# A change to a kernel

A Trainium2 kernel in raw Bass. Each change is traced through the code before it is run; then its result is given, and at the end why.

## The inputs

From the reference program:

~~~python
D_MODEL = 1024
BATCH = 1
SEQ = 128
DEPTH = 1
DEC_BATCH = 1
DEC_SEQ = 512
PAST_LEN = 128
GRID_W = 64
N_BRANCH = 4
BRANCH_WIDTH = D_MODEL // 4
FT_GROUPS = 4
FT_GROUP = BRANCH_WIDTH // FT_GROUPS
RW_HEAD = 64
RW_HEADS = BRANCH_WIDTH // RW_HEAD
RW_LORA_W = 32
RW_LORA_A = 32
RW_LORA_G = 64
RW_GN_EPS = 64e-5
GLA_HEADS = 4
GLA_DV = BRANCH_WIDTH // GLA_HEADS
GLA_DK = GLA_DV // 2
GLA_KEY_WIDTH = GLA_HEADS * GLA_DK
GLA_RANK = 16
GLA_TAU = 16.0
GLA_CHUNK = 64
CONV_W = 3
N_EXPERTS = 64
EXPERT_FF = 256
SHARED_FF = 256
TOP_K = 8
N_GROUPS = 8
TOPK_GROUPS = 4
ROUTED_SCALE = 2.5
MOE_BLOCK = 128
NORM_EPS = 1e-6
IN_SIZES = (BRANCH_WIDTH,
            BRANCH_WIDTH, BRANCH_WIDTH, BRANCH_WIDTH,
            2 * RW_LORA_W, 2 * RW_LORA_A, RW_LORA_G,
            GLA_KEY_WIDTH, GLA_KEY_WIDTH, BRANCH_WIDTH,
            2 * GLA_RANK, BRANCH_WIDTH,
            BRANCH_WIDTH, BRANCH_WIDTH, BRANCH_WIDTH,
            N_BRANCH * D_MODEL)
~~~

The reference program's inputs, by name, type and shape:

~~~text
x_prompt: float32 [1, 128, 1024]
x_sample: float32 [1, 512, 1024]
state_rwkv: float32 [1, 1, 2, 4, 64, 64]
state_gla: float32 [1, 1, 2, 4, 32, 64]
c: float32 [1, 1024]
c_ctx: float32 [1024]
w_mod: float32 [1, 1024, 6144]
b_mod: float32 [1, 6144]
g_norm_mix: float32 [1, 1024]
g_norm_ffn: float32 [1, 1024]
w_in: float32 [1, 1024, 6880]
rw_w0: float32 [1, 2, 256]
rw_w_up: float32 [1, 2, 32, 256]
rw_a0: float32 [1, 2, 256]
rw_a_up: float32 [1, 2, 32, 256]
rw_g_up: float32 [1, 64, 256]
rw_k_k: float32 [1, 256]
rw_k_a: float32 [1, 256]
rw_r_k: float32 [1, 4, 64]
rw_ln_w: float32 [1, 256]
rw_ln_b: float32 [1, 256]
gla_a_up: float32 [1, 2, 16, 128]
gla_a_b: float32 [1, 2, 128]
gla_norm: float32 [1, 256]
conv_w: float32 [1, 3, 256]
w_branch: float32 [1, 4, 256, 1024]
w_out: float32 [1, 1024, 1024]
w_router: float32 [1, 1024, 64]
b_router: float32 [1, 64]
we_gate: float32 [1, 64, 1024, 256]
we_up: float32 [1, 64, 1024, 256]
we_down: float32 [1, 64, 256, 1024]
ws_gate: float32 [1, 1024, 256]
ws_up: float32 [1, 1024, 256]
ws_down: float32 [1, 256, 1024]
g_final: float32 [1024]
~~~

## The kernel

This version passes the check below. Parts that the changes do not touch are left out, as marked.

~~~python
from contextlib import ExitStack
import numpy as np
import concourse.bass as bass
from concourse import mybir
F32, U32, I32 = mybir.dt.float32, mybir.dt.uint32, mybir.dt.int32
ALU = mybir.AluOpType
ACT = mybir.ActivationFunctionType
AX = mybir.AxisListType
P = 128
D = 1024
KD = D // P
T_LAT, T_CTX = 512, 128
T = T_LAT + T_CTX
# ... lines 14 to 23 left out
GA = 64
# ... lines 25 to 28 left out
(IDENT, HEADS, LT, GT, LE, GE, LEV_F, LEV_B) = (0, 1, 2, 3, 4, 5, 6, 13)
(ONES, GBLK, C_END) = (20, 21, 23)
CHUNK = P // 2
NQ = T // CHUNK
(IDENT64, LT64, GT64, LE64, GE64, LEV_F64, LEV_B64, N_MASK) = (0, 1, 2, 3, 4, 5, 11, 17)
class Chain:
    def __init__(self, eng, sem):
        self.eng, self.sem, self.base, self.k = eng, sem, 0, 0
    def link(self, ins):
        ins.then_inc(self.sem, 1)
        self.k += 1
        self.eng.wait_ge(self.sem, self.base + self.k)
    def laps(self, n, per):
        return _Laps(self, n, per)
# ... lines 43 to 62 left out
class Tools:
# ... lines 64 to 76 left out
    def sem(self, name):
        self.used.append(self.nc.alloc_semaphore(f"{self.stage}_{name}"))
        return self.used[-1]
    def sems(self, *names):
        return [self.sem(n) for n in names]
    def ring(self, name, n):
        return [self.sem(f"{name}{i}") for i in range(n)]
def norm_and_project(nc, m):
# ... lines 85 to 87 left out
    with Tools(nc, "norm_and_project") as a:
# ... lines 89 to 116 left out
        with nc.Block() as block:
            @block.sync
            def _(sp):
# ... lines 120 to 127 left out
                sp.dma_start(m.const[:, 0:P], m.constants[:, 0:P]).then_inc(ident_in, 16)
# ... lines 129 to 141 left out
                sp.dma_start(m.const[:, P:], m.constants[:, P:]).then_inc(const_in, 16)
# ... lines 143 to 363 left out
        for lo, hi in ((0, 512), (512, T)):
# ... lines 365 to 367 left out
def project_and_prepare(nc, m, r):
    C0 = -float(np.exp(-0.5))
    KK_AT, ZW, ZA, GATE_AT, BONUS_AT = (10, 0), ((10, 1), (12, 1)), ((11, 0), (13, 0)), (17, 0), (17, 1)
    with Tools(nc, "rwkv_prepare") as a:
# ... lines 372 to 387 left out
        with nc.Block() as block:
# ... lines 389 to 507 left out
            def _(pe):
                def low_rank(d, first):
                    at = first + 32 * d
# ... lines 511 to 555 left out
def rwkv_scan(nc, m, r):
    NL, C = len(LEVELS) - 2, CHUNK
# ... lines 558 to 563 left out
    with Tools(nc, "rwkv_scan") as a:
# ... lines 565 to 573 left out
        Snat, Sout, step = two("Snat", [P, 2, C]), two("Sout", [P, 2, C]), two("step", [P, 2, NQ])
        ps = [a.ps(f"ps_scan{d}", [P, 4, 512]) for d in range(2)]
        sem2 = lambda n: [a.sem(f"{n}_{d}") for d in range(2)]
# ... lines 577 to 593 left out
        with nc.Block() as block:
            @block.sync
            def _(sp):
                sp.dma_start(masks[:].rearrange("p n t -> p (n t)"), m.rwkv_masks).then_inc(masks_in, 16)
# ... lines 598 to 634 left out
            def _(pe):
                ident = lambda par: m.const[rows(par), C * par:C * par + C]
                def tokens(d, ap, q):
# ... lines 638 to 686 left out
                def turn(k):
                    src, dst, lo, hi = turns[k]
# ... lines 689 to 691 left out
                    for q in range(lo, hi):
                        for c in range(2):
                            for par in range(2):
                                at = (q - lo) * 2 * C + c * C
# ... lines 696 to 757 left out
                def turned_states(d, src, done):
                    for c in range(2):
                        for par in range(2):
                            mm = pe.matmul(ps[d][rows(par), 3, c * C:(c + 1) * C], src[d][rows(par), c], ident(par),
# ... lines 762 to 811 left out
            def _(act):
# ... lines 813 to 818 left out
                def copy_turn(k):
                    src, dst, lo, hi = turns[k]
                    d, b = banks_of_turn[k % 4]
                    act.wait_ge(turned, k + 1)
                    act.activation(dst[:, lo:hi, :], ps[d][:, b, 0:(hi - lo) * 2 * C].rearrange(
# ... lines 824 to 871 left out
            def _(dve):
                def gates(d, n):
                    i = min(chunk(d, n), chunk(d, n + 1))
                    return step[d][:, :, i:i + 1].to_broadcast([P, 2, C])
# ... lines 876 to 917 left out
                for d in range(2):
                    dve.tensor_mul(step[d][:, :, 0:NQ - 1], r.mid[d][:, :, 0:NQ - 1], r.mid[d][:, :, 1:NQ]
# ... lines 920 to 941 left out
def rwkv(nc, m):
    spare = lambda lo, n: m.proj[:, lo:lo + n, :].rearrange("p a t -> p (a t)")
# ... lines 944 to 963 left out
def gla_and_merge(nc, m):
# ... lines 965 to 969 left out
    cs = lambda n: m.const[:, n * P:(n + 1) * P]
# ... lines 971 to 978 left out
    with Tools(nc, "gla_and_merge") as a:
# ... lines 980 to 992 left out
        S = [late[:, 4 * T + d * BW:4 * T + (d + 1) * BW] for d in range(2)]
# ... lines 994 to 1009 left out
        w_in, ahead = a.ring("wm_in", 2), a.sem("out_ahead")
# ... lines 1011 to 1020 left out
        with nc.Block() as block:
            @block.sync
            def _(sp):
                for d in range(2):
                    lo = GA + 32 * d
                    sp.dma_start(up[lo:lo + 16, :], m.gla_a_up[0, d]).then_inc(up_in, 16)
                def tile(f):
                    n, i = TILES[f]
                    sp.wait_ge(done, f - 1)
                    sp.dma_start(w[:, f % 2, :], m.w_merge[i * NB + n]).then_inc(w_in[f % 2], 16)
                unused = m.y_dram[MIN_BLOCKS * P:, :].rearrange("(r p) d -> p r d", p=P)
                def define(r, n):
                    sp.dma_start(unused[:, r:r + n, :], m.const[:, 0:D].unsqueeze(1).to_broadcast([P, n, D])
                                 ).then_inc(rows_defined, 16)
                to_define, step, at = MAX_BLOCKS - MIN_BLOCKS, 6, 0
                for f in range(2, NF):
                    tile(f)
                    if f >= 4 and f not in range(DENSE + 5, DENSE + 9) and at < to_define:
                        define(at, min(step, to_define - at))
                        at += step
                    if f == 2:
# ... lines 1042 to 1060 left out
                sp.wait_ge(rows_defined, 16 * -(-to_define // step))
# ... lines 1062 to 1091 left out
            def _(pe):
                def half_tile(f, h):
# ... lines 1094 to 1102 left out
                    for k in range(5 * h, 5 * h + 5):
# ... lines 1104 to 1109 left out
                        for lo, hi in ((0, 512), (512, T)):
                            if k < KD:
                                mm = pe.matmul(logit(b)[:, lo:hi], w[:, f % 2, k * P:(k + 1) * P], hT[:, k, lo:hi],
                                               start=(k == 0), stop=(k == KD - 1))
                            else:
                                mm = pe.matmul(drive(b)[:, lo:hi], w[:, f % 2, k * P:(k + 1) * P],
                                               m.branch[:, 2 * n + k - KD, lo:hi], start=(k == KD), stop=(k == KD + 1))
# ... lines 1117 to 1151 left out
                for j in range(2 * NF):
# ... lines 1153 to 1159 left out
                    if j == 2:
                        pe.wait_ge(up_in, 32)
                        pe.wait_ge(y_ready, 3)
                        for d in range(2):
                            at = slice(GA + 32 * d, GA + 32 * d + 16)
                            for lo, hi in ((0, 512), (512, T)):
                                mm = pe.matmul(wide[:, d, lo:hi], up[at, :], pr[at, GDGA, lo:hi], start=True, stop=True)
                        mm.then_inc(up_mm, 1)
                    if j == 3:
                        pe.wait_ge(x_out, 2)
                        for t in range(NT):
                            for c in range(2):
                                mm = pe.transpose(work[:, (2 * t + c) * P:(2 * t + c + 1) * P],
                                                  pr[:, GV + c, t * P:(t + 1) * P], m.const[:, 0:P])
# ... lines 1174 to 1176 left out
                    if j == TURN_AT:
                        pe.wait_ge(prods, 2)
                        pe.wait_ge(copied, NR)
                        for d in range(2):
                            for t in range(NT):
                                mm = pe.transpose(work[:, (NT * d + t) * P:(NT * d + t + 1) * P],
                                                  kd[:, d, t * P:(t + 1) * P], m.const[:, 0:P])
# ... lines 1184 to 1191 left out
            def _(act):
                ch = Chain(act, act_chain)
# ... lines 1194 to 1213 left out
                def turned(to, mm, out):
                    act.wait_ge(mm, 1)
                    for lo in range(0, 2 * T, 512):
                        hi = min(lo + 512, 2 * T)
                        act.activation(to[:, lo:hi], work[:, lo:hi], ACT.Copy).then_inc(out, 1)
# ... lines 1219 to 1254 left out
            def _(dve):
                ch = Chain(dve, dve_chain)
                mask = m.const[:, GBLK * P:(GBLK + 2) * P]
# ... lines 1258 to 1283 left out
                def start(n):
# ... lines 1285 to 1289 left out
                    at = w - 1 if d == 0 else w
                    dve.tensor_sub(diff[n % BUF].rearrange("p (n w) -> p n w", w=2 * w), c,
                                   c[:, :, at:at + 1].to_broadcast([P, T // (2 * w), 2 * w])).then_inc(from_mid, 1)
# ... lines 1293 to 1307 left out
                def copy(n):
# ... lines 1309 to 1313 left out
                    for d in dirs:
                        hold = asks(cs(IDENT if li is None else (LEV_F, LEV_B)[d] + li).bitcast(U32), n)
# ... lines 1316 to 1402 left out
N_EXP, N_GRP, TOP_K, TOP_G, FF = 64, 8, 8, 4, 256
STRIP, PARTS = 32, T // 32
QUADS = N_EXP // 4
MIN_BLOCKS, MAX_BLOCKS, MAX_ROUNDS = T * TOP_K // P, 174, 44
IDX_BLOCKS = MAX_BLOCKS + 2
# ... lines 1408 to 1412 left out
(C_IOTA, C_P, C_TOK, C_REV, C_REV_P, C_LANE, C_LIMIT, C_EVEN, C_TURN, C_J, C_EDGE, C_EDGE_MORE, C_SIZE, C_SIZE_MORE,
 C_TURN_SIZE, C_DONE, C_FIRST, C_FIRST_MORE, C_CAP, C_LAST) = np.cumsum(
# ... lines 1415 to 1417 left out
class Room:
    def __init__(self, *regions):
        self.regions, self.used = regions, [0] * len(regions)
    def take(self, shape, dt=F32):
        n = int(np.prod(shape[1:]))
        at = next(i for i, r in enumerate(self.regions) if self.used[i] + n <= r.shape[1])
        ap = self.regions[at][:, self.used[at]:self.used[at] + n]
        self.used[at] += n
# ... lines 1426 to 1431 left out
def place_experts(m):
# ... lines 1433 to 1436 left out
    part = lambda at, n: free[:, at:at + n]
# ... lines 1438 to 1440 left out
    m.exp_sg, m.exp_hs, m.exp_hsT = (pairs(part(6 * D + 2 * FF * n, 2 * FF)) for n in range(3))
    m.wide = part(6 * D + 6 * FF, 4 * P).rearrange("p (j e) -> p j e", e=N_EXP)
    beyond = flat(m.proj[:])[:, KD * D + NT * D:]
# ... lines 1444 to 1449 stand in the diff
    m.shared_sg, m.shared_hs, m.shared_hsT = part(0, FF), pairs(part(FF, 2 * FF)), pairs(part(3 * FF, 2 * FF))
    m.list_f = part(5 * FF, 4 * P).rearrange("p (g q j) -> p g q j", g=4, q=4)
    m.list_u = part(5 * FF + 4 * P, P).bitcast(U32)
def output_and_route(nc, m):
    with Tools(nc, "output_and_route") as a:
# ... lines 1455 to 1469 left out
        idx_u, idx_g, eq_g = room.take([P, 8], U32), room.take([P, 8]), room.take([P, TOP_G, N_GRP])
# ... lines 1471 to 1474 left out
        addr_u, tok_u = room.take([P, NT, 8], U32), room.take([P, NT], U32)
        no_token = room.take([P, N_EXP * T // P], U32)
# ... lines 1477 to 1497 left out
        ps_gu, ps_y = a.ps("ps_gu", [P, 2 * FF]), a.ps("ps_y", [P, D])
        (w_in, r_in, mix_mm, mix_out, sq_ok, ms_ok, rms_ok, h2_ok, h2_store, turned, h2T_ok, r_mm, r_out, gu_mm, sig_ok,
         hs_ok, hs_turned, hsT_ok, y_mm, y_out, m_ok, pos_mm, pos_ok, zeroed, list_zero, addr_ok, scattered, cnt_mm,
         tab_ok, tab_store, tab_in, e_chain, quarters_ok, move_ok, move_mm, row_ok, row_mm) = a.sems(*(f"e_{n}" for n in (
            "w_in", "r_in", "mix_mm", "mix_out", "sq_ok", "ms_ok", "rms_ok", "h2_ok", "h2_store", "turned", "h2T_ok", "r_mm",
            "r_out", "gu_mm", "sig_ok", "hs_ok", "hs_turned", "hsT_ok", "y_mm", "y_out", "m_ok", "pos_mm", "pos_ok",
            "zeroed", "list_zero", "addr_ok", "scattered", "cnt_mm", "tab_ok", "tab_store", "tab_in", "chain",
# ... lines 1505 to 1507 left out
        given = lambda at, n: rc[:, at:at + n]
        ident, ones, before = (m.const[:, n * P:(n + 1) * P] for n in (IDENT, ONES, LT))
        row = lambda ap, n: ap.unsqueeze(1).to_broadcast([P, n, ap.shape[1]])
        with nc.Block() as block:
            @block.sync
            def _(sp):
# ... lines 1514 to 1524 left out
                for t in range(NT):
                    sp.wait_ge(quarters_ok, t + 1)
# ... lines 1527 to 1537 stand in the diff
                pool.memset(no_token[:], T).then_inc(zeroed, 1)
                pool.wait_ge(zeroed, 1)
                pool.dma_start(m.list_dram.rearrange("(p n) a -> p (n a)", p=P), no_token[:]).then_inc(list_zero, 16)
# ... lines 1541 to 1548 left out
                def scatter(t):
                    pool.wait_ge(addr_ok, t + 1)
                    for j in range(TOP_K):
                        pool.indirect_dma_start(
                            m.list_dram, bass.IndirectOffsetOnAxis(ap=addr_u[:, t, j:j + 1], axis=0),
# ... lines 1554 to 1564 left out
                for g in range(4):
                    pool.indirect_dma_start(m.list_u[:, g * STRIP:(g + 1) * STRIP], None,
                                            m.list_dram.rearrange("(r p) c -> r (p c)", p=STRIP),
                                            bass.IndirectOffsetOnAxis(ap=m.list_row[:, g:g + 1], axis=0)).then_inc(list_in, 16)
            @block.tensor
            def _(pe):
# ... lines 1571 to 1577 left out
                def turn(t):
# ... lines 1579 to 1581 left out
                    for k in range(KD):
                        mm = pe.transpose(ps_t[:, k * P:(k + 1) * P], h2[:, t % 2, k::KD], ident)
# ... lines 1584 to 1591 left out
                def gate_up(t):
                    pe.wait_ge(hs_ok, t)
                    for k in range(KD):
                        mm = pe.matmul(ps_gu[:].rearrange("p (c n) -> p c n", c=2), h2T[t][:, k, :],
# ... lines 1596 to 1603 left out
                def down(t):
                    pe.wait_ge(hs_ok, t + 1)
                    pe.wait_ge(h2T_ok, NT)
                    for k in range(2):
                        mm = pe.transpose(ps_t[:, k * P:(k + 1) * P], hs[:, t % 2, k * P:(k + 1) * P], ident)
# ... lines 1609 to 1643 left out
            def _(act):
# ... lines 1645 to 1658 left out
                def gate(t):
                    act.wait_ge(gu_mm, t + 1)
                    act.wait_ge(hs_ok, t)
                    act.activation(sg[:], ps_gu[:, 0:FF], ACT.Sigmoid).then_inc(sig_ok, 1)
# ... lines 1663 to 1678 left out
            def _(dve):
                ch = Chain(dve, e_chain)
# ... lines 1681 to 1698 left out
                def silu(t):
# ... lines 1700 to 1702 left out
                    ch.link(dve.tensor_mul(hs[:, t % 2, :], sg[:], ps_gu[:, 0:FF]))
                    dve.tensor_mul(hs[:, t % 2, :], hs[:, t % 2, :], ps_gu[:, FF:]).then_inc(hs_ok, 1)
# ... lines 1705 to 1736 left out
                def places(t):
# ... lines 1738 to 1742 left out
                    ch.link(dve.scalar_tensor_tensor(out=addr[:, t, :], in0=idx_e[:, t, :], scalar=float(T),
# ... lines 1744 to 1766 left out
                ch.link(dve.scalar_tensor_tensor(out=key[:], in0=cnt[:], scalar=float(N_EXP), in1=given(C_REV, N_EXP),
                                                 op0=ALU.mult, op1=ALU.add))
                ch.link(dve.tensor_mul(tmp[:], cnt[:], ident[:, 0:N_EXP]))
                ch.link(dve.tensor_reduce(cnt_p[:], tmp[:], AX.X, ALU.add))
                ch.link(dve.scalar_tensor_tensor(out=key_p[:], in0=cnt_p[:], scalar=float(N_EXP), in1=given(C_REV_P, 1),
                                                 op0=ALU.mult, op1=ALU.add))
                ch.link(dve.tensor_scalar(hit[:], key[:], key_p[:], None, ALU.is_gt))
# ... lines 1774 to 1780 left out
                ch.link(dve.tensor_tensor(over[:], by(by_rank[:, 0:1, :], 4, N_EXP),
                                          given(C_LIMIT, 4 * N_EXP).rearrange("p (r e) -> p r e", r=4), ALU.is_gt))
# ... lines 1783 to 1790 left out
                ch.link(dve.scalar_tensor_tensor(out=blocks[:], in0=large[:], scalar=float(ROUND_SMALL), in1=rounds[:],
# ... lines 1792 to 1803 left out
                ch.link(dve.scalar_tensor_tensor(out=inside[:, 0:2], in0=turn[:], scalar=-float(ROUND_LARGE), in1=inside[:, 0:2],
# ... lines 1805 to 1814 left out
                ch.link(dve.scalar_tensor_tensor(out=rank[:], in0=slot[:], scalar=float(QUADS), in1=by(quad[:].unsqueeze(2), 3, 4),
# ... lines 1816 to 1826 left out
                ch.link(dve.scalar_tensor_tensor(out=list_row8[:], in0=by(turn[:].unsqueeze(2), 2, 4), scalar=float(LARGE[0]),
                                                 in1=list_row8[:], op0=ALU.mult, op1=ALU.add))
                ch.link(dve.tensor_scalar(list_row8[:], list_row8[:], 0.0, float(PARTS - 1), ALU.max, ALU.min))
                ch.link(dve.scalar_tensor_tensor(out=list_row8[:], in0=found[:, 0:2, :], scalar=float(PARTS), in1=list_row8[:],
# ... lines 1831 to 1834 left out
                ch.link(dve.scalar_tensor_tensor(out=before_round[:], in0=inside[:, 2:3], scalar=float(ROUND_LARGE),
# ... lines 1836 to 1842 left out
                ch.link(dve.tensor_scalar(c(N_LARGE), c(N_LARGE), float(QUADS), None, ALU.subtract))
                ch.link(dve.tensor_scalar(c(N_SMALL), half[:], -1.0, float(QUADS // 2), ALU.mult, ALU.add))
# ... lines 1845 to 1852 left out
                by_slot = lambda at: given(at, 4 * QUADS).rearrange("p (j g) -> p j g", j=4)
# ... lines 1854 to 1858 left out
                for n, of in enumerate((flat(first), given(C_CAP, N_EXP))):
                    ch.link(dve.tensor_mul(tmp[:], of, hit[:]))
                    ch.link(dve.tensor_reduce(of_expert[:, n:n + 1], tmp[:], AX.X, ALU.add))
                    last = dve.tensor_scalar(diag2[:, n, :], ident[:, 0:N_EXP], of_expert[:, n:n + 1], float(STRIP), ALU.mult,
# ... lines 1863 to 1866 left out
                        ch.link(last)
                silu(2)
                ch.link(dve.tensor_copy(m.iota_e, iota_e))
# ... lines 1870 to 1875 stand in the diff
    RING, ON_PE, LAPS = TOP_K, 5, 2
    room = Room(m.slots)
    rows = room.take([P, LAPS, RING, D])
# ... lines 1879 to 1898 left out
    def on_gpsimd(pool):
        rows_ready(pool)
        for n in range(NT * TOP_K):
# ... lines 1902 to 1906 left out
            pool.indirect_dma_start(rows[:, t % LAPS, j, :], None, m.y_dram,
                                    bass.IndirectOffsetOnAxis(ap=m.y_row[:, t, j:j + 1], axis=0)
# ... lines 1909 to 1927 left out
    def on_vector(dve):
        rows_ready(dve)
        ch = Chain(dve, chain)
        def diagonals(t):
            dve.tensor_mul(diag[:, t % 2], m.const[:, 0:P].unsqueeze(1).to_broadcast([P, ON_PE, P]),
# ... lines 1933 to 1960 left out
def experts(nc, m):
    Q = 4
    with Tools(nc, "experts") as a:
        w_gu, w_dn, idx_all, list_f = m.w_gu, m.w_dn, m.idx_all, m.list_f
# ... lines 1965 to 1970 stand in the diff
        gathered, xT_ok, sig_ok, mul_ok, hs_ok, hs_turned, hsT_ok, y_store = (a.ring(f"b_{n}", 2) for n in (
            "gathered", "xT_ok", "sig_ok", "mul_ok", "hs_ok", "hs_turned", "hsT_ok", "y_store"))
        gu_in, dn_in = a.ring("b_gu_in", SLOTS), a.ring("b_dn_in", SLOTS)
# ... lines 1974 to 1976 left out
        laps = lambda eng: count(eng, N_LAPS, MIN_BLOCKS // 2, MAX_BLOCKS // 2)
        last_lap = lambda eng: count(eng, LAST_LAP, MIN_BLOCKS // 2 - 1, MAX_BLOCKS // 2 - 1)
        ident = m.const[:, 0:P]
        pool_done, list_turn, list_ok = a.sems("b_pool_done", "b_list_turn", "b_list_ok")
        list2_in, list2_ok, list2_turn, y_chain = a.sems("b_list2_in", "b_list2_ok", "b_list2_turn", "b_y_chain")
        pos8, at_row, at_cap, turns3 = m.pos8, *(a.sb(n, [P, NT, TOP_K]) for n in ("at_row", "at_cap", "turns3"))
        HALF2 = IDX_BLOCKS - P
        s_gu_mm, s_sig, s_mul, s_hs_ok, s_turned, s_hsT_ok, s_y_mm, s_y_out = a.sems(
            "s_gu_mm", "s_sig", "s_mul", "s_hs_ok", "s_turned", "s_hsT_ok", "s_y_mm", "s_y_out")
        def entry(eng, row, c, low, top):
            return eng.value_load(m.table[0:1, bass.ds(TAB * row + c, 1)], min_val=low, max_val=top)
# ... lines 1988 to 1992 left out
        sum_sync, sum_gpsimd, sum_tensor, sum_scalar, sum_vector = combine(
            a, m, (ps_y[:], flat(ps_gu[:])), rows_ready)
        with nc.Block() as block:
            @block.sync
            def _(sp):
                total = laps(sp)
                of = lambda ap, e: ap[0][bass.ds(e, 1)]
                def expert(v, s):
                    return entry(sp, v, V_EXPERT + s, 0, N_EXP - 1)
                def done(v, s):
                    return entry(sp, v, V_DONE + s, 1, MAX_BLOCKS)
# ... lines 2004 to 2020 left out
                for b in range(2):
                    sp.sem_inc(hsT_ok[b], 1)
                for c in range(2):
                    sp.sem_inc(y_half_ok[c][1], 1)
# ... lines 2025 to 2045 left out
                for b in range(2):
                    sp.wait_ge(y_store[b], 16 * total)
                sp.sem_inc(all_stored, 1)
                sum_sync(sp)
            @block.gpsimd
            def _(pool):
                pool.memset(m.zero[:], 0.0).then_inc(pool_done, 1)
                n = laps(pool)
                for g in range(Q):
                    pool.indirect_dma_start(m.list_u[:, g * STRIP:(g + 1) * STRIP], None,
                                            m.list_dram.rearrange("(r p) c -> r (p c)", p=STRIP),
                                            bass.IndirectOffsetOnAxis(ap=m.list_row[:, Q + g:Q + g + 1], axis=0)
# ... lines 2058 to 2064 stand in the diff
                                     ).then_inc(pool_done, 1)
                    pool.wait_ge(pool_done, 4 * i + 2 * b + 2)
                    pool.tensor_add(tick[:], m.zero[:], m.zero[:]).then_inc(pool_done, 1)
                    for g in range(Q):
                        pool.indirect_dma_start(xg[:, b, g * D // Q:(g + 1) * D // Q], None, quarters,
# ... lines 2070 to 2079 stand in the diff
                for b in range(2):
                    gather(b, 0)
                for b in range(2):
                    ahead(b, 0)
                ahead(0, 1)
                store(0, 0, 1)
                ahead(1, 1)
                with pool.Fori(2, n) as i:
                    store(1, i - 2, i - 1)
                    ahead(0, i)
                    store(0, i - 1, i)
                    ahead(1, i)
                n1 = last_lap(pool)
                store(1, n1 - 1, n1)
                store(0, n1, n)
                store(1, n1, n)
                sum_gpsimd(pool)
                for b in range(2):
                    pool.wait_ge(gathered[b], 16 * Q * n + 16 * Q)
            @block.tensor
# ... lines 2100 to 2105 stand in the diff
                    for k in range(KD):
                        mm = pe.matmul(ps_sgu[:], m.merged[:, k, t * P:(t + 1) * P], w_gu[:, SHARED, k // 4, :, k % 4, :],
                                       start=(k == 0), stop=(k == KD - 1))
                    mm.then_inc(s_gu_mm, 1)
                def shared_down(t):
                    pe.wait_ge(s_hs_ok, t - 2)
                    pe.wait_ge(s_hsT_ok, t - 2)
                    for k in range(2):
                        mm = pe.transpose(ps_st[:, k, :], m.shared_hs[:, t % 2, k * P:(k + 1) * P], ident)
# ... lines 2115 to 2126 left out
                shared_down(4)
                pe.wait_ge(list2_ok, 1)
                pe.wait_ge(s_hs_ok, 2)
# ... lines 2130 to 2135 stand in the diff
                    at = at if at in ([0], [0, 2]) else list(range(Q))
                    return [(slots[g], g * STRIP, (at + [Q])[n + 1] * STRIP) for n, g in enumerate(at)]
                def turn_hs(b, lap):
                    pe.wait_ge(hs_ok[b], lap)
                    for k in range(2):
                        mm = pe.transpose(ps_gu[:, b, k * P:(k + 1) * P], hs[:, b, k * P:(k + 1) * P], ident)
                    mm.then_inc(hs_turned[b], 1)
                def down(b, lap, slots, arrivals):
# ... lines 2144 to 2146 left out
                    for c in range(2):
                        pe.wait_ge(y_half_ok[c][1 - b], lap)
                        for k in range(2):
                            for s, lo, hi in tiles(slots):
                                mm = pe.matmul(ps_y[lo:hi, c * 512:(c + 1) * 512], hsT[:, b, k * P + lo:k * P + hi],
                                               w_dn[:, s, k, c * 512:(c + 1) * 512], start=(k == 0), stop=(k == 1))
                        mm.then_inc(y_mm, 1)
                def gate_up(b, lap, slots, arrivals, before):
# ... lines 2155 to 2158 left out
                    for k in range(KD):
                        if before and k == KD - 2:
                            turn_hs(*before[0:2])
                        for s, lo, hi in tiles(slots):
                            mm = pe.matmul(ps_gu[lo:hi, b, :].rearrange("p (c n) -> p c n", c=2), xT[:, b, k, lo:hi],
                                           w_gu[:, s, k // 4, :, k % 4, :], start=(k == 0), stop=(k == KD - 1))
                    mm.then_inc(gu_mm, 1)
                def rounds(sizes, many, lap, v):
# ... lines 2167 to 2169 left out
                    for n in range(per * many):
                        arrivals = 32 * v + 32 * (n // per + 1)
                        slots = of_strip[n % per * Q:(n % per + 1) * Q]
                        at = lap + (n // 2 + 1)
                        gate_up(n % 2, at, slots, arrivals, before)
                        if before:
                            down(*before)
                        before = n % 2, at, slots, arrivals
# ... lines 2178 to 2180 left out
                lap_small, r_small = count(pe, LAP_SMALL, 4, MAX_BLOCKS // 2), count(pe, N_LARGE, 2, MAX_ROUNDS)
# ... lines 2182 to 2187 left out
            def _(act):
                n = laps(act)
                def gate(b, i):
                    act.wait_ge(gu_mm, 2 * i + b + 1)
                    act.activation(sg[:, b, :], ps_gu[:, b, 0:FF], ACT.Sigmoid).then_inc(sig_ok[b], 1)
                def copy_y(b, i):
                    act.wait_ge(y_mm, 4 * i + 2 * b + 2)
                    act.wait_ge(y_store[b], 16 * i)
                    act.activation(y[:, b, 512:D], ps_y[:, 512:D], ACT.Copy).then_inc(y_half_ok[1][b], 1)
                def copy_hs(b, i):
                    act.wait_ge(hs_turned[b], i + 1)
                    act.activation(hsT[:, b, :], ps_gu[:, b, 0:FF], ACT.Copy).then_inc(hsT_ok[b], 1)
# ... lines 2200 to 2210 left out
                def shared_down(t):
                    act.wait_ge(s_turned, t - 1)
                    act.activation(m.shared_hsT[:, t % 2, :], ps_st[:].rearrange("p k t -> p (k t)"), ACT.Copy
# ... lines 2214 to 2232 left out
            def _(dve):
                n = laps(dve)
                dve.wait_ge(list_turn, 1)
# ... lines 2236 to 2241 stand in the diff
                    dve.transpose(xT[:, b].rearrange("p k (g j) -> p k g j", g=Q),
                                  xg[:, b, :].rearrange("p (g k i) -> p k g i", g=Q, k=KD)).then_inc(xT_ok[b], 1)
                def swish(b, i):
                    dve.wait_ge(sig_ok[b], i + 1)
                    dve.wait_ge(hs_turned[b], i)
                    dve.tensor_mul(hs[:, b, :], sg[:, b, :], ps_gu[:, b, 0:FF]).then_inc(mul_ok[b], 1)
                    dve.wait_ge(mul_ok[b], i + 1)
                    dve.tensor_mul(hs[:, b, :], hs[:, b, :], ps_gu[:, b, FF:]).then_inc(hs_ok[b], 1)
                def copy_y(b, i):
                    dve.wait_ge(y_mm, 4 * i + 2 * b + 1)
                    dve.wait_ge(y_store[b], 16 * i)
                    dve.tensor_copy(y[:, b, 0:512], ps_y[:, 0:512]).then_inc(y_half_ok[0][b], 1)
                def lap(i):
                    swish(0, i)
                    copy_y(1, i - 1)
                    turn_x(0, i + 1)
# ... lines 2258 to 2264 stand in the diff
                        [P, TOP_K, N_EXP]), ALU.is_equal))
                    for n, to in enumerate((at_row, at_cap)):
                        ch.link(dve.tensor_mul(m.product, m.wide, row(m.first_cap[:, n, :])))
                        ch.link(dve.tensor_reduce(to[:, t, :], m.product, AX.X, ALU.add))
                def rows_done():
                    ch.link(dve.tensor_add(at_row[:], at_row[:], pos8))
                    ch.link(dve.tensor_tensor(turns3[:], at_cap[:], pos8, ALU.is_le))
                    for r in (2, 3):
                        ch.link(dve.scalar_tensor_tensor(out=m.product[:, 0:NT, 0:TOP_K], in0=at_cap[:], scalar=float(r), in1=pos8,
                                                         op0=ALU.mult, op1=ALU.is_le))
                        ch.link(dve.tensor_add(turns3[:], turns3[:], m.product[:, 0:NT, 0:TOP_K]))
                    ch.link(dve.scalar_tensor_tensor(out=at_cap[:], in0=at_cap[:], scalar=float(ROUND_LARGE * P), in1=turns3[:],
# ... lines 2277 to 2286 left out
                for b in range(2):
                    dve.wait_ge(gathered[b], 16 * Q)
# ... lines 2289 to 2300 stand in the diff
                swish(1, 0)
                copy_y(0, 0)
                rows_of(1)
# ... lines 2304 to 2325 left out
def trunk_kernel(nc, dram):
    m = Stage()
    m.cond, m.lora, m.vectors, m.w_mix = (
        dram["cond"], dram["lora"], dram["vectors"], dram["w_mix"])
    m.w_merge, m.constants, m.route_constants, m.dft_channel = (
        dram["w_merge"], dram["constants"], dram["route_constants"], dram["dft_channel"])
    m.dft_lat, m.dft_ctx, m.x_prompt, m.x_sample = (
        dram["dft_lat"], dram["dft_ctx"], dram["x_prompt"], dram["x_sample"])
    m.state_rwkv, m.state_gla, m.w_mod, m.b_mod = (
        dram["state_rwkv"], dram["state_gla"], dram["w_mod"], dram["b_mod"])
    m.g_norm_mix, m.g_norm_ffn, m.rw_g_up, m.gla_a_up = (
        dram["g_norm_mix"], dram["g_norm_ffn"], dram["rw_g_up"], dram["gla_a_up"])
    m.w_out, m.w_router, m.b_router, m.we_gate = (
        dram["w_out"], dram["w_router"], dram["b_router"], dram["we_gate"])
    m.we_up, m.we_down, m.ws_gate, m.ws_up = (
# ... lines 2341 to 2347 stand in the diff
    m.mod_dram = scratch("mod_dram", [2, 6, D])
    m.hT_dram = scratch("hT_dram", [P, KD, T])
    m.h2_dram = scratch("h2_dram", [T, D])
    m.list_dram = scratch("list_dram", [N_EXP * T, 1], U32)
    m.tab_dram = scratch("tab_dram", [MAX_ROUNDS, TAB], I32)
    m.y_dram = scratch("y_dram", [MAX_BLOCKS * P, D])
    with Tools(nc, "trunk_kernel") as whole:
        m.const = whole.sb("const", [P, C_END * P])
        m.vec = whole.sb("vec", [P, N_VEC])
        m.zero = whole.sb("zero", [P, 1])
        with ExitStack() as branch_life:
# ... lines 2359 to 2373 left out
            m.y_row = whole.sb("y_row", [P, NT, TOP_K], U32)
            m.list_row = whole.sb("list_row", [P, 8], U32)
# ... lines 2376 to 2383 left out
def constants():
    i, j = np.meshgrid(np.arange(P), np.arange(P), indexing="ij")
# ... lines 2386 to 2393 left out
    out = np.concatenate([b.astype(np.float32) for b in blocks], axis=1)
    assert out.shape[1] == C_END * P
    return out
def rwkv_masks():
    i, j = np.meshgrid(np.arange(P) % CHUNK, np.arange(CHUNK), indexing="ij")
    blocks = [i == j, i < j, i > j, i <= j, i >= j]
    for h in LEVELS[:-1]:
        blocks.append((i // (2 * h) == j // (2 * h)) & (i % (2 * h) < h) & (j % (2 * h) >= h))
    for h in LEVELS[:-1]:
        blocks.append((i // (2 * h) == j // (2 * h)) & (i % (2 * h) >= h) & (j % (2 * h) < h))
    out = np.concatenate([b.astype(np.float32) for b in blocks], axis=1)
    assert out.shape[1] == N_MASK * CHUNK
    return out
def fourier_constants():
    k = np.arange(64)
    one = np.exp(-2j * np.pi * np.outer(k, k) / 64)
    ch = np.kron(np.eye(2), one)
    channel = np.concatenate([ch.real, -ch.imag], axis=1)
    grid = np.kron(np.exp(-2j * np.pi * np.outer(np.arange(8), np.arange(8)) / 8), one) / np.sqrt(8 * 64 * 64)
    seq = np.exp(-2j * np.pi * np.outer(np.arange(P), np.arange(P)) / P) / np.sqrt(P * 64)
    lat = np.stack([grid.real, grid.imag], axis=0).reshape(2, 4, P, T_LAT).transpose(2, 1, 0, 3)
    ctx = np.stack([seq.real, seq.imag], axis=1)
    f = lambda v: np.ascontiguousarray(v.astype(np.float32))
    return f(channel), f(lat), f(ctx)
def pack_inputs(v):
    w = v["w_in"][0].reshape(P, KD, -1)
    zeros = lambda n: np.zeros((P, KD, n), np.float32)
    cols = lambda a, n: w[:, :, a:a + n]
    mix = np.concatenate([cols(0, 1152), cols(1152, 64), cols(1728, 16), zeros(16), cols(1744, 16), zeros(16),
                          cols(1216, 512), cols(1760, 1024)], axis=2)
# ... lines 2424 to 2426 left out
    merge = np.concatenate([merge, branch], axis=3).reshape(KD * NB, P, (KD + 2) * P)
    col = lambda a: a.reshape(-1, P).T
    vectors = np.concatenate([col(v[n][0]) for n in (
        "rw_w0", "rw_a0", "rw_k_k", "rw_k_a", "rw_r_k", "rw_ln_w", "rw_ln_b", "gla_a_b", "gla_norm", "conv_w")]
                             + [np.arange(P, dtype=np.float32)[:, None] // 32], axis=1)
    cond = np.stack([v["c_ctx"].reshape(P, KD), v["c"].reshape(P, KD)], axis=2)
# ... lines 2433 to 2439 stand in the diff
    each = lambda v: np.repeat(v, QUADS).tolist()
    large, small = np.array(LARGE), np.array(SMALL)
    ends, starts = (lambda v: np.cumsum(v)[:-1]), (lambda v: np.cumsum(v) - v)
    limits = each(STRIP * small) + sum((each(STRIP * large * r) for r in (1, 2, 3)), [])
    out = np.concatenate([row(*range(N_EXP)), p, p + P * np.arange(NT)[None], row(*range(N_EXP - 1, -1, -1)), N_EXP - 1 - p,
# ... lines 2445 to 2447 left out
                          row(*small[:-1]), row(*(large - small)[:-1]), row(*np.diff(large)),
                          row(*-(-np.cumsum(small) // 4)), row(*each(starts(small))), row(*each(starts(large) - starts(small))),
                          row(*each(large))], axis=1).astype(np.float32)
    assert ((-(-np.cumsum(large) // 4)) == -(-np.cumsum(small) // 4) + 1).all()
# ... lines 2452 to 2458 left out
def kernel(**inputs):
    import concourse.bacc as bacc
    from concourse.bass_utils import run_bass_kernel_spmd
    v = {name: np.asarray(a) for name, a in inputs.items()}
    arrays = {name: np.ascontiguousarray(v[name]) for name in _INS}
# ... lines 2464 to 2468 left out
    dram = {name: nc.dram_tensor(name, a.shape, mybir.dt.from_np(a.dtype), kind="ExternalInput").ap()
            for name, a in arrays.items()}
    for name, shape in _OUTS:
        dram[name] = nc.dram_tensor(name, shape, F32, kind="ExternalOutput").ap()
    trunk_kernel(nc, dram)
    r = run_bass_kernel_spmd(nc, [arrays], core_ids=[0])
    return tuple(r.results[0][name] for name, _ in _OUTS)
~~~

## The check

Each version is built for the chip and then run in the instruction-level simulator with its race detector on. The run must end, and the outputs must be finite and agree with the reference within bounds. A version can fail by a data race, a semaphore race, a deadlock, NaN or inf, wrong values, a read of memory that it has not written, or a refusal by the build. The simulator fills memory that was never written with NaN and refuses most reads of bytes that still belong to an earlier tile.

## Change 1, to the kernel above

~~~diff
--- before.py
+++ after.py
@@ -1444,6 +1444,11 @@
     m.idx_all = beyond[:, 0:4 * IDX_BLOCKS].bitcast(U32).rearrange("p (r g) -> p r g", g=4)
     m.pos8 = beyond[:, 4 * IDX_BLOCKS:4 * IDX_BLOCKS + NT * TOP_K].rearrange("p (t j) -> p t j", t=NT)
     extra = m.extra[:]
+    levels = m.const[:, LEV_F * P:ONES * P]
+    m.row_base = levels[:, 512:512 + IDX_BLOCKS]
+    m.no_row = levels[:, 768:768 + IDX_BLOCKS]
+    m.y_idx = levels[:, 1024:1024 + IDX_BLOCKS].bitcast(U32)
+    m.list_c, m.y_at = levels[:, 1280:1280 + P], levels[:, 1500:1502].bitcast(U32)
     m.product = extra[:, 0:TOP_K * N_EXP].rearrange("p (j e) -> p j e", e=N_EXP)
     m.iota_e, m.first_cap = extra[:, 512:512 + N_EXP], extra[:, 576:576 + 2 * N_EXP].rearrange("p (c e) -> p c e", c=2)
     m.idx_e = extra[:, 704:704 + NT * TOP_K].rearrange("p (t j) -> p t j", t=NT)
@@ -1527,11 +1532,12 @@
                     if t >= 1:
                         sp.wait_ge(h2_store, 16 * t)
                     sp.dma_start(m.h2_dram[t * P:(t + 1) * P, :], h2_quarters[:, t % 2, :]).then_inc(h2_store, 16)
+                sp.dma_start(m.row_base, m.row_base_in).then_inc(tab_in, 16)
                 sp.wait_ge(tab_ok, 1)
                 sp.dma_start(m.tab_dram, tab[0:MAX_ROUNDS, :]).then_inc(tab_store, 16)
                 sp.wait_ge(tab_store, 16)
                 sp.dma_start(m.table[:], m.tab_dram.rearrange("b c -> (b c)").unsqueeze(0)).then_inc(tab_in, 16)
-                sp.wait_ge(tab_in, 16)
+                sp.wait_ge(tab_in, 32)
                 sp.wait_ge(h2_store, 16 * NT)
             @block.gpsimd
             def _(pool):
@@ -1870,6 +1876,7 @@
                 dve.wait_ge(row_mm, 1)
                 ch.link(dve.tensor_copy(m.first_cap, ps_r[:, 256:256 + 2 * N_EXP].rearrange("p (c e) -> p c e", c=2)))
                 dve.wait_ge(list_in, 64)
+                ch.link(dve.tensor_copy(m.list_c, m.list_u))
                 ch.link(dve.tensor_copy(m.list_f, m.list_u.rearrange("p (g j) -> p g j", g=4).unsqueeze(2).to_broadcast(
                     [P, 4, 4, P // 4])))
 def combine(a, m, ps, rows_ready):
@@ -1965,6 +1972,7 @@
         xg, xT, y, sg, hs, hsT = m.exp_xg, m.exp_xT, m.exp_y, m.exp_sg, m.exp_hs, m.exp_hsT
         idx = a.sb("idx_b", [P, 2, Q], U32)
         tick = a.sb("tick", [P, 1])
+        y_at, at_done = m.y_at, a.sem("b_at_done")
         ps_sgu, ps_st, ps_sy = a.ps("ps_shared_gu", [P, 2, FF]), a.ps("ps_shared_t", [P, 2, P]), a.ps("ps_shared_y", [P, D])
         ps_gu = a.ps("ps_gu_b", [P, 2, 2 * FF])
         ps_y = a.ps("ps_y_b", [P, D])
@@ -2058,7 +2066,6 @@
                                             ).then_inc(list2_in, 16)
                 pool.wait_ge(list_ok, 1)
                 quarters = m.h2_dram.rearrange("t (q c) -> (t q) c", q=Q)
-                y_blocks = m.y_dram.rearrange("(r p) d -> r p d", p=P)
                 def gather(b, i):
                     pool.wait_ge(pool_done, 4 * i + 2 * b + 1)
                     pool.tensor_copy(idx[:, b, :], idx_all[:, bass.ds(2 * i + b, 1), :].rearrange("p a g -> p (a g)")
@@ -2070,10 +2077,13 @@
                                                 bass.IndirectOffsetOnAxis(ap=idx[:, b, g:g + 1], axis=0),
                                                 bounds_check=Q * T - 1, oob_is_err=False).then_inc(gathered[b], 16)
                 def store(b, i, made):
+                    pool.tensor_copy(y_at[:, b:b + 1], m.y_idx[:, bass.ds(2 * i + b, 1)]).then_inc(at_done, 1)
+                    pool.wait_ge(at_done, 4 * i + 2 * b + 1)
                     for c in range(2):
                         pool.wait_ge(y_half_ok[c][b], made + b)
-                    pool.dma_start(y_blocks[bass.ds(2 * i + b, 1)].rearrange("a p d -> p (a d)"), y[:, b, :]
-                                   ).then_inc(y_store[b], 16)
+                    pool.tensor_add(tick[:], m.zero[:], m.zero[:]).then_inc(at_done, 1)
+                    pool.indirect_dma_start(m.y_dram, bass.IndirectOffsetOnAxis(ap=y_at[:, b:b + 1], axis=0), y[:, b, :], None,
+                                            bounds_check=MAX_BLOCKS * P - 1, oob_is_err=False).then_inc(y_store[b], 16)
                 def ahead(b, i):
                     pool.wait_ge(xT_ok[b], i + 1)
                     gather(b, i + 1)
@@ -2100,6 +2110,7 @@
             def _(pe):
                 for g in range(Q):
                     mm = pe.transpose(ps_gu[:, 0, g * P:(g + 1) * P], list_f[:, g].rearrange("p q j -> p (q j)"), ident)
+                mm = pe.transpose(ps_gu[:, 1, 0:P], m.list_c, ident)
                 mm.then_inc(list_turn, 1)
                 def shared_gate_up(t):
                     pe.wait_ge(s_hs_ok, t - 3)
@@ -2130,6 +2141,7 @@
                 for g in range(Q):
                     mm = pe.transpose(ps_sgu[:, g // 2, g % 2 * P:(g % 2 + 1) * P], list_f[:, g].rearrange("p q j -> p (q j)"),
                                       ident)
+                mm = pe.transpose(ps_st[:, 0, :], m.list_c, ident)
                 mm.then_inc(list2_turn, 1)
                 def tiles(slots):
                     at = [0] + [g for g in range(1, Q) if slots[g] != slots[g - 1]]
@@ -2236,6 +2248,11 @@
                 dve.tensor_scalar(idx_all[:, 0:P, :].rearrange("p r g -> p g r"),
                                   ps_gu[:, 0, :].rearrange("p (g r) -> p g r", g=Q),
                                   float(Q), m.vec[:, QUAD:QUAD + 1], ALU.mult, ALU.add).then_inc(list_ok, 1)
+                ch = Chain(dve, y_chain)
+                def stored_rows(lo, hi, tokens):
+                    ch.link(dve.tensor_scalar(m.no_row[:, lo:hi], tokens, float(T - 1), float(MAX_BLOCKS * P), ALU.is_gt, ALU.mult))
+                    ch.link(dve.tensor_add(m.y_idx[:, lo:hi], m.no_row[:, lo:hi], m.row_base[:, lo:hi]))
+                stored_rows(0, P, ps_gu[:, 1, 0:P])
                 def turn_x(b, i):
                     dve.wait_ge(gathered[b], 16 * Q * i + 16 * Q)
                     dve.wait_ge(gu_mm, 2 * i + b - 1)
@@ -2258,7 +2275,6 @@
                     swish(1, i)
                     copy_y(0, i)
                     turn_x(1, i + 1)
-                ch = Chain(dve, y_chain)
                 row = lambda ap: ap.unsqueeze(1).to_broadcast([P, TOP_K, N_EXP])
                 def rows_of(t):
                     ch.link(dve.tensor_tensor(m.wide, row(m.iota_e), m.idx_e[:, t, :].unsqueeze(2).to_broadcast(
@@ -2289,12 +2305,14 @@
                     dve.transpose(xT[:, b].rearrange("p k (g j) -> p k g j", g=Q),
                                   xg[:, b, :].rearrange("p (g k i) -> p k g i", g=Q, k=KD)).then_inc(xT_ok[b], 1)
                 dve.wait_ge(list2_in, 64)
+                ch.link(dve.tensor_copy(m.list_c, m.list_u))
                 dve.tensor_copy(m.list_f, m.list_u.rearrange("p (g j) -> p g j", g=4).unsqueeze(2).to_broadcast(
                     [P, 4, 4, P // 4])).then_inc(list2_ok, 1)
                 dve.wait_ge(list2_turn, 1)
                 ch.link(dve.tensor_scalar(idx_all[:, P:IDX_BLOCKS, :].rearrange("p r g -> p g r"),
                                           ps_sgu[:].rearrange("p a (b r) -> p (a b) r", b=2)[:, :, 0:HALF2],
                                           float(Q), m.vec[:, QUAD:QUAD + 1], ALU.mult, ALU.add))
+                stored_rows(P, IDX_BLOCKS, ps_st[:, 0, 0:HALF2])
                 swish(0, 0)
                 rows_of(0)
                 turn_x(0, 1)
@@ -2341,7 +2359,7 @@
         dram["we_up"], dram["we_down"], dram["ws_gate"], dram["ws_up"])
     m.ws_down, m.g_final, m.y_prompt, m.y_sample = (
         dram["ws_down"], dram["g_final"], dram["y_prompt"], dram["y_sample"])
-    m.rwkv_masks = dram["rwkv_masks"]
+    m.rwkv_masks, m.row_base_in = dram["rwkv_masks"], dram["row_base"]
     m.new_rwkv, m.new_gla = (
         dram["new_rwkv"], dram["new_gla"])
     scratch = lambda name, shape, dt=F32: nc.dram_tensor(name, shape, dt, kind="Internal").ap()
@@ -2433,7 +2451,8 @@
     lora = np.concatenate([v["rw_w_up"][0].reshape(64, BW), v["rw_a_up"][0].reshape(64, BW)], axis=0)
     c = np.ascontiguousarray
     return {"w_mix": c(mix), "w_merge": c(merge), "vectors": c(vectors), "cond": c(cond), "lora": c(lora),
-            "rwkv_masks": rwkv_masks()}
+            "rwkv_masks": rwkv_masks(),
+            "row_base": c((np.arange(P)[:, None] + P * np.arange(IDX_BLOCKS)[None]).astype(np.float32))}
 def route_constants():
     p = np.arange(P)[:, None]
     row = lambda *v: np.broadcast_to(np.array(v), (P, len(v)))
~~~

### Trace

1. The hunks in order.
   - `place_experts`: `m.row_base`, `m.no_row`, `m.y_idx`, `m.list_c`, `m.y_at` as views of `m.const[:, LEV_F*P:ONES*P]`.
   - Route stage, sync: one more DMA on `tab_in`; the wait goes from 16 to 32.
   - Route stage, vector: a copy of `m.list_u` into `m.list_c`.
   - Experts setup: `y_at`, semaphore `b_at_done`.
   - `store`: the plain DMA to `y_blocks` becomes a copy of an index column, a tick and a scatter into `m.y_dram` that drops indices above 22271.
   - Tensor: one more transpose before `list_turn` (`ps_gu` b=1) and one before `list2_turn` (`ps_st`).
   - Vector: `stored_rows` twice, `ch` created earlier, a second copy into `list_c`.
   - Host: new input `row_base` [128, 176].

2. Columns. `levels` is 6·128=768 to 20·128=2560, 1792 wide. `row_base` takes 512..688, `no_row` 768..944, `y_idx` 1024..1200, `list_c` 1280..1408, `y_at` 1500..1502. None overlap and all fit. In absolute terms they start at 1280. `ident`, `before` (LT, 256..384) and the `define` source (0..1024) lie below; `ones` starts at 2560. The LEV masks are read in `gla_and_merge`, which is an earlier stage block. No printed later reader of the level masks is hit.

3. `tab_in`. Two DMAs give 32, and the only printed wait is for 32, the full sum, so no partial count can satisfy it. Both transfers have landed before the stage ends.

4. First list. The vector engine makes `list_c` after `list_in` 64, as fp32 from u32, and `ch.link` waits for it. `list_u[p, g*32+j]` is the token of block p and row g*32+j; its transpose has the row on the partition and the block in the column. `row_base` is p + 128·r, the same layout. For the free value T=640, `tokens > 639` gives 22272, so every such index is ≥ 22272 and is dropped. Blocks 174 and 175 start at 22272 and are dropped as well. The largest sum is below 2^24, so fp32 is exact.

5. PSUM. `ps_gu[:, 1, 0:P]` is in a second bank; `list_turn` sits on the last transpose, and TensorE completes in order. The vector engine reads it inside linked instructions, before it raises `xT_ok[1]`, which the first gate_up of b=1 needs for its operand (the wait itself is left out). `ps_st` was last read by the ScalarE `shared_down(4)` copy; the matmuls after that transpose consume its output, their wait being in left-out lines. Tile sum: `ps_sgu` 1, `ps_st` 1, `ps_sy` 2, `ps_gu` 2, `ps_y` 2 banks, 8 as before.

6. Does the second write of `list_c` overtake the first transpose? The vector engine has passed `dve.wait_ge(list_turn, 1)`, so the read is over. The PE's second read waits on `list2_ok`, raised after the linked copy. Closed.

7. Is `y_idx` complete when Pool reads it? `list_ok` is raised before `stored_rows`, so that wait alone would not do. But `store(0, 0, 1)` comes after `ahead(0, 1)`, which waits `xT_ok[0]` ≥ 2; this is `turn_x(0, 1)`, behind both linked `stored_rows`. The whole of `y_idx` is ordered.

8. Counts of `at_done`: store(0,0) copy 1, wait 1, tick 2; store(1,0) copy 3, wait 3, tick 4; store(0,1) copy 5, wait 4·1+1=5. A middle trip i=10 runs store(1,8): wait 35, then store(0,9): wait 37. The tail is store(1,n1-1), store(0,n1), store(1,n1), in the same sequence. The counts hold.

9. Is `y_at[:, b]` free at the next copy? The copy now stands before the `y_half_ok` waits. For store(1,i-1) the last wait is `ahead(1, i)`, meaning `turn_x(1, i)`; the vector engine's `copy_y(1, i-2)` before it waited `y_store[1]` ≥ 16(i-2), so only stores up to i-3 are known finished. The scatter of store(1,i-2) may still be running. Whether that matters depends on when the offsets are read: the Trainium skill's DMA page has the Pool Q7 cores compute the descriptors, which would take the offsets at issue. How the checker attributes the read is not shown. Possible race, not certain.

10. Contents of `y_dram`. Formerly `store` wrote all 128 rows of every block. `define` fills only `m.y_dram[MIN_BLOCKS * P:, :]`, with MIN_BLOCKS = 640·8/128 = 40. Rows 0..5119 depended entirely on the full-block stores. Now a row with token 640 is skipped. An expert's tokens rarely fill whole strips of 32, so blocks 0..39 contain such rows, and nothing printed writes them.

11. Who reads them? `combine` gathers with `m.y_dram` as the whole source and `m.y_row` as offsets. By value, `y_row` names only rows of real tokens, all of which are stored. So values would be right if only the named rows counted as read. But the existing `define` writes 134 blocks called `unused`, which no offset can name unless a block was made and stored. That costly fill has a use only if the gather's whole source must hold written data. Under that rule the skipped rows of blocks 0..39 are unwritten memory in the gather's source. Rows of blocks from 40 on stay covered by `define`.

12. Scatter operands: an fp32 source [128, 1024], a u32 offset column, `bounds_check` 22271 and `oob_is_err=False`, the same form as the gather with sides swapped. The indices in one scatter are unique (p + 128·r). In `store`, `tick` is rewritten only after the wait on `at_done` for the index copy before it. `y_store` still receives one 16 per store.

13. Weighing. The index arithmetic, semaphore counts and PSUM uses hold. Two risks remain: the reuse of `y_at` without a completion wait, and the padding rows below block 40 that no one writes. The second occurs with any normal routing and contradicts the reason `define` exists, so it ranks first. The forecast is a refused read of never-written `y_dram` rows at the first combine gather.

Verdict before the run: it reads memory that it has not written, or goes out of bounds (chance of passing: 35 in 100).

### Result

The version failed with a data race.

~~~text
RaceCondition: Single-core race (core 0)
WRITE(const_49) without proper synchronization with prior op READ(const_49) that updates experts_b_y_store0 to 16, but this WRITE only waited on experts_b_y_store0 >= 0 since its last clear or decrement (17 increments before that are not counted).
Prior Instruction I-8671 :  PL DMACopy out=[dt.float32@y_dram_set:[[1024, 22272], [1, 1024]]] in=[dt.float32@proj_set:[[14080, 128], [1, 1024]], dt.uint32@const_49_set+2268:[[2944, 128], [1, 1]], R[Pool_val_22271_8669]] queue=qPoolDynamic mode=Copy oob_is_err=False cce_op=AluOpType.bypass single_packet=False ant_dge_precooked=False  update:S[experts_b_y_store0]+=16
Current Instruction I-8751 :  PL TensorCopy out=[dt.uint32@const_49_set+2268:[[2944, 128], [1, 1]]] in=[dt.uint32@const_49_set:R[Pool_tmp_8760][[2944, 128], [1, 1]]]  update:S[experts_b_at_done]++1
~~~

## Trying a fix

Step 9 found it. Element 2268 of `const_49` is 768 + 1500, so `y_at[:, 0]`: I-8671 is a scatter still reading that offset column, I-8751 a later `store(0, ...)` copy rewriting it. `store` must first wait for `y_store[b]` at 16 per earlier store of `b`.

~~~diff
--- before.py
+++ after.py
@@ -2078,4 +2078,5 @@
                                                 bounds_check=Q * T - 1, oob_is_err=False).then_inc(gathered[b], 16)
                 def store(b, i, made):
+                    pool.wait_ge(y_store[b], 16 * i)
                     pool.tensor_copy(y_at[:, b:b + 1], m.y_idx[:, bass.ds(2 * i + b, 1)]).then_inc(at_done, 1)
                     pool.wait_ge(at_done, 4 * i + 2 * b + 1)
~~~

Before `store(b, i)` exactly i scatters of that b have been issued, so 16·i is their full sum and the offset column is free. The wait depends only on scatters already issued, so no cycle arises, and `at_done` counts stay as they were. The risk left is that of steps 10 and 11: padding rows of `y_dram` below block 40, which the combine gather may refuse if the whole source must be written. Chance of passing: 70 in 100.

The patched version ran through, but was refused by a rule of the check.

~~~text
negative_wait: it waits on a semaphore against a negative constant, or a register that may be negative, for which a chip waits for ever: leave such a wait out: ['Pool_tmp_8824', 'Pool_tmp_8838']
~~~

### A second try, on top of the first

The first race no longer shows: the run ended, but the patch fell short of the rule on waits. The message names two Pool registers, not their lines. In `store(1, ...)` the added wait is 16·i and the `at_done` wait 4·i + 3; called with `i - 2` they become 16·i - 32 and 4·i - 5, with `n1 - 1` 16·n1 - 16 and 4·n1 - 1. Likely one such pair has a bound below zero. The change's `at_done` wait would then be refused too, so both are mended. Eight counts given beforehand raise every `at_done` target to 4·i + 2·b + 9. The direct `y_store` wait goes: `y_half_ok[c][b]` at `made + b` follows `copy_y(b, i)`, which itself waited for `y_store[b]` at 16·i, so the index copy moves below those waits.

~~~diff
--- before.py
+++ after.py
@@ -2029,4 +2029,5 @@
                 for b in range(2):
                     sp.sem_inc(hsT_ok[b], 1)
+                sp.sem_inc(at_done, 8)
                 for c in range(2):
                     sp.sem_inc(y_half_ok[c][1], 1)
@@ -2078,9 +2079,8 @@
                                                 bounds_check=Q * T - 1, oob_is_err=False).then_inc(gathered[b], 16)
                 def store(b, i, made):
-                    pool.wait_ge(y_store[b], 16 * i)
-                    pool.tensor_copy(y_at[:, b:b + 1], m.y_idx[:, bass.ds(2 * i + b, 1)]).then_inc(at_done, 1)
-                    pool.wait_ge(at_done, 4 * i + 2 * b + 1)
                     for c in range(2):
                         pool.wait_ge(y_half_ok[c][b], made + b)
+                    pool.tensor_copy(y_at[:, b:b + 1], m.y_idx[:, bass.ds(2 * i + b, 1)]).then_inc(at_done, 1)
+                    pool.wait_ge(at_done, 4 * i + 2 * b + 9)
                     pool.tensor_add(tick[:], m.zero[:], m.zero[:]).then_inc(at_done, 1)
                     pool.indirect_dma_start(m.y_dram, bass.IndirectOffsetOnAxis(ap=y_at[:, b:b + 1], axis=0), y[:, b, :], None,
~~~

The first `store` waits for 8 + 1 = 9 and each later one for all earlier counts plus its copy, so every target is a full sum. Even with `i` or `n1` bounded by 0, the targets 4·i + 3 and 4·n1 + 7 stay positive. Column reuse now rests on the chain through `y_half_ok`, which the race detector should follow. The remaining risk is that the refused registers belong to other waits. Chance of passing: 77 in 100.

The patched version passed the check.

The run confirms the patch as a whole; it was not run on a chip. It cures the race. Which two registers were refused stays a guess, and the eight added counts were not tested alone. By the printed `pool.Fori(2, n)` the targets 16·i - 32 and 4·i - 5 start at 0 and 3. If that pair was refused, no negative value would have been reached, and the eight counts only satisfy the check's rule; they take no part in the cure of the race. The index copy no longer overlaps the `y_half_ok` waits. The risk of steps 10 and 11 was not met, though `define` still fills only blocks from 40 on.

## Why change 1 failed

The deciding rule comes from the race message: the check counts a scatter's read of its offsets as lasting until the DMA's semaphore update. Before the change `store` was a plain DMA with its block in a register, so there was no offset column to protect.

The second refusal gives its own rule: a wait whose register may be negative by its bounds is refused, because a chip waits for ever on a negative target.

Harm from the race on a chip is unclear (not run): the Trainium skill's page on DMA has Q7 cores compute SWDGE descriptors, which suggests that the offsets are read early, but that alone does not show when they are free for reuse.

The trace in hindsight. Step 9 found this race, for b=1, with correct counts, and then left it as "Possible race, not certain". The assumption was that offsets might count as read at issue. The printed code pointed the other way: `gather(b, i + 1)` rewrites `idx[:, b, :]` only after `xT_ok[b]`, and `turn_x` raises that after waiting for the full `gathered[b]` of the DMAs that used it. The missing order does not depend on the routing and is met well before any `combine` gather, so step 13 should have put it on top.

Steps 10 and 11 inferred from `define` that the whole of `m.y_dram` had to be written. The patched version passed with `define` unchanged, so this check does not refuse the gather for rows left out by the scatter. The run does not show whether it counts only the gathered rows as read or the scatter's whole destination as written.

Step 8 confirmed the values of the `at_done` counts, but not whether a target such as 4·i - 5 in a register could be taken as possibly negative.

To carry over. When a plain DMA becomes an indirect one, treat its offset tile as in use until that DMA's semaphore arrives, and check that a wait derived from that semaphore stands before the next write of the offsets, not merely before the next DMA.
